# A change to a kernel

A Trainium2 kernel in raw Bass. Each change is traced through the code before it is run; then its result is given, and at the end why.

## The inputs

From the reference program:

~~~python
D_MODEL = 1024
BATCH = 1
SEQ = 1024
DEPTH = 1
DEC_BATCH = 1
DEC_SEQ = 32
PAST_LEN = 128
CHUNK = 64
D_POOL = 512
N_POOL_GROUPS = 4
POOL_GROUP = D_POOL // N_POOL_GROUPS
POOL_WINDOWS = (2, 4, 8, 16)
POOL_HIST = max(POOL_WINDOWS) - 1
D_CONV = 512
CONV_WIDTH = 31
CONV_HIST = CONV_WIDTH - 1
N_EXPERT_GROUPS = 4
EXPERTS_PER_GROUP = 8
TOP_K_INNER = 2
D_EXPERT = 256
IN_COLS = D_POOL + 2 * D_CONV + 2 * D_MODEL
RMS_EPS = 1e-6
LN_EPS = 1e-5
kernel_name = "gated_pool_conformer_hiermoe_stream"
_drawn_inputs = setup_inputs
def setup_inputs(seed: int = 0) -> dict:
    key = jax.random.key(seed)
    ks = jax.random.split(key, 24)
    n = lambda k, s, sc: jax.random.normal(k, s, jnp.float32) * sc
    G, E, F = N_EXPERT_GROUPS, EXPERTS_PER_GROUP, D_EXPERT
    return {
        'x_prompt': n(ks[0], (BATCH, SEQ, D_MODEL), 1.0),
        'x_sample': n(ks[1], (DEC_BATCH, DEC_SEQ, D_MODEL), 1.0),
        'state_pool': n(ks[2], (DEPTH, DEC_BATCH, POOL_HIST, D_POOL), 1.0),
        'state_conv': n(ks[3], (DEPTH, DEC_BATCH, CONV_HIST, D_CONV), 0.5),
        'g_mix': 1.0 + n(ks[4], (DEPTH, D_MODEL), 0.05),
        'w_in': n(ks[5], (DEPTH, D_MODEL, IN_COLS), D_MODEL ** -0.5),
        'w_pool_grp': n(ks[6], (DEPTH, N_POOL_GROUPS, POOL_GROUP, POOL_GROUP), POOL_GROUP ** -0.5),
        'pool_scale': 1.0 + n(ks[7], (DEPTH, D_POOL), 0.1),
        'w_pool_out': n(ks[8], (DEPTH, D_POOL, D_MODEL), D_POOL ** -0.5),
        'w_dw': n(ks[9], (DEPTH, CONV_WIDTH, D_CONV), CONV_WIDTH ** -0.5),
        'b_dw': n(ks[10], (DEPTH, D_CONV), 0.02),
        'ln_g': 1.0 + n(ks[11], (DEPTH, D_CONV), 0.05),
        'ln_b': n(ks[12], (DEPTH, D_CONV), 0.02),
        'w_conv_out': n(ks[13], (DEPTH, D_CONV, D_MODEL), D_CONV ** -0.5),
        'w_out': n(ks[14], (DEPTH, D_MODEL, D_MODEL), D_MODEL ** -0.5),
        'g_ffn': 1.0 + n(ks[15], (DEPTH, D_MODEL), 0.05),
        'w_rg': n(ks[16], (DEPTH, D_MODEL, G), D_MODEL ** -0.5),
        'b_rg': n(ks[17], (DEPTH, G), 0.01),
        'w_re': n(ks[18], (DEPTH, D_MODEL, G * E), D_MODEL ** -0.5),
        'b_re': n(ks[19], (DEPTH, G * E), 0.01),
        'w_gate': n(ks[20], (DEPTH, G, E, D_MODEL, F), D_MODEL ** -0.5),
        'w_up': n(ks[21], (DEPTH, G, E, D_MODEL, F), D_MODEL ** -0.5),
        'w_down': n(ks[22], (DEPTH, G, E, F, D_MODEL), F ** -0.5),
        'g_final': 1.0 + n(ks[23], (D_MODEL,), 0.05),
    }
def setup_inputs(seed=0):
    import zlib
    import numpy as np
    out = dict(_drawn_inputs(seed))
    spreads = {}
    factors = {'ln_b': 4.574, 'b_re': 3.455, 'b_rg': 5.94}
    for name, (base, spread) in spreads.items():
        noise = np.random.default_rng([zlib.crc32(name.encode()), seed]).standard_normal(out[name].shape)
        drawn = base * np.exp(spread * noise) if base else spread * noise
        out[name] = __import__('jax').numpy.asarray(drawn.astype(out[name].dtype))
    for name, factor in factors.items():
        out[name] = (out[name] * factor).astype(out[name].dtype)
    return out
~~~

## The kernel

This version passes the check below. Parts that the changes do not touch are left out, as marked.

~~~python
from contextlib import ExitStack
import concourse.bass as bass
from concourse import mybir
ACT = mybir.ActivationFunctionType
ALU = mybir.AluOpType
AX = mybir.AxisListType
F32 = mybir.dt.float32
F32R = mybir.dt.float32r
BF16 = mybir.dt.bfloat16
U32 = mybir.dt.uint32
I32 = mybir.dt.int32
P = 128
D = 1024
KD = D // P
# ... lines 15 to 17 left out
T = SEQ + DEC
# ... lines 19 to 21 left out
CH = T // 3
CHUNKS = 3
D_POOL = 512
D_CONV = 512
GR = D_POOL // P
PH = 15
CW = 31
HIST = CW - 1
UW = PH + SEQ + PH + DEC
VW = HIST + SEQ + HIST + DEC
CWID = SEQ + HIST + DEC
G = 4
E = 8
GE = G * E
F = 256
KF = F // P
NR = G + GE
CAP = 104
# ... lines 40 to 47 stand in the diff
EARLY = 6
BATCHES = ((0, EARLY), (EARLY, TILES))
WIDE = max(b - a for a, b in BATCHES)
RMS_EPS = 1e-6
LN_EPS = 1e-5
def build(nc, I, O):
    with ExitStack() as ctx:
        def sem(name):
            return ctx.enter_context(nc.semaphore(name))
        cursor = [16512]
        def region(nbytes):
            o = cursor[0]
            cursor[0] += (nbytes + 31) // 32 * 32
            assert cursor[0] <= 229344, cursor
            return o
        def at(name, shape, dt, offset):
            return nc.alloc_sbuf_tensor_at(name, shape, dt, offset=offset)
        def small(name, shape, dt=F32):
# ... lines 66 to 73 left out
        r_yp = region(2 * GR * T * 4)
        r_w = region(6 * KD * P * 4)
        r_s = region(2 * T * 4)
# ... lines 77 to 86 left out
        xs = at("xs", [P, XS, D], F32, r_yp)
        xn = at("xn", [P, XN, D], F32, r_yp + XS * D * 4)
        g_mix_b = at("g_mix_b", [P, D], F32, r_yp + (XS + XN) * D * 4)
        squares = at("squares", [P, D], F32, r_s)
        first_root = at("first_root", [P, 1], F32, r_s + 2 * D * 4)
        r_x = r_m + 30304
        W_AT = [(r_w + s * 4096, r_w + 12288 + s * 4096) for s in range(3)] + [(r_x, r_s + 4096)]
        w_raw = [at(f"w_raw{s}", [P, KD, P], F32, a) for s, (a, b) in enumerate(W_AT)]
        w_lo = [at(f"w_lo{s}", [P, KD, P], F32R, a) for s, (a, b) in enumerate(W_AT)]
        w_hi = [at(f"w_hi{s}", [P, KD, P], F32R, b) for s, (a, b) in enumerate(W_AT)]
# ... lines 97 to 103 left out
        assert 2 * UW * 4 <= 8704 and r_win + 8704 + T * 4 <= r_x
        d_hi = at("d_hi", [P, GR, T], F32R, r_yp)
        d_lo = at("d_lo", [P, GR, T], F32R, r_yp + GR * T * 4)
        y_hi = at("y_hi", [P, GR, T], F32R, r_yp)
        y_lo = at("y_lo", [P, GR, T], F32R, r_yp + GR * T * 4)
# ... lines 109 to 112 left out
        S = at("S", [P, 2, T], F32, r_s)
# ... lines 114 to 116 left out
        ln_pairs = at("ln_pairs", [P, 2, 2, LN_W], F32, r_s)
        ln_total = at("ln_total", [P, 2, LN_W], F32, r_s + 16 * LN_W)
        assert 24 * LN_W <= 2 * T * 4
        xr = at("xr", [P, 2, 512], F32, r_s)
        WO_AT = [[r_yp + q * 2 * T * 4 for q in range(4)], [r_uv + q * 8192 for q in range(4)]]
        wo_raw = [[at(f"wo_raw{h}{q}", [P, 2, 512], F32, o) for q, o in enumerate(WO_AT[h])] for h in range(2)]
        wo_lo = [[at(f"wo_lo{h}{q}", [P, 2, 512], F32R, o) for q, o in enumerate(WO_AT[h])] for h in range(2)]
        wo_hi = [[at(f"wo_hi{h}{q}", [P, 2, 512], F32R, o + 4096) for q, o in enumerate(WO_AT[h])] for h in range(2)]
        Gc = [at(f"Gc{j}", [P, T], F32, r_yp + (2 + j) * T * 4) for j in range(6)] + [S[:, 0, :], S[:, 1, :]]
# ... lines 126 to 136 left out
        h2 = at("h2", [P, 2, D], F32, r_w)
        h2T = at("h2T", [P, 2, KD, P], F32, r_w + 8192)
        g_ffn_b = at("g_ffn_b", [P, D], F32, r_w + 16384)
        w_r = at("w_r", [P, KD, NR], F32, r_w + 20480)
        b_r = at("b_r", [P, NR], F32, r_w + 21632)
        L = at("L", [P, TILES, NR], F32, r_w + 21792)
        squares2 = at("squares2", [P, D], F32, r_s + 4096)
# ... lines 144 to 168 left out
        assert cur[0] <= r_wo + 4096
        N9 = [P, TILES]
        nmax = const("nmax", [P, 1], start=r_s + 8192)
        np_f = const("np_f", [P, 1])
        swap = const("swap", N9)
        assert cur[0] <= r_s + 8448
        tg = const("tg", [P, WIDE, G], start=r_w + 23104)
        gm = const("gm", [P, WIDE])
        best = const("best", [P, TILES, E])
        at_best = const("at_best", [P, TILES, E], U32)
        pair = const("pair", [P, 2, WIDE])
        g_col = const("g_col", [P, KD])
        assert cur[0] <= r_w + 24576
        Ek = const("Ek", [P, 2, TILES, GE], start=r_yp + 28320)
        A = const("A", [P, TILES, GE], BF16)
        tmp = const("tmp", [P, 2, WIDE, GE])
        assert cur[0] <= r_yp + 32768
        slot_f = const("slot_f", [P, CAP], start=r_yp + 32768)
        rank = const("rank", [P, 2, TILES])
        gmax = const("gmax", N9)
        dg = const("dg", [P, TILES, G])
        zsum = const("zsum", N9)
        ex = const("ex", N9)
        den = const("den", N9)
        ge8 = const("ge8", [P, PASSES - 1])
        assert cur[0] <= r_yp + 33792
        slot_rows = const("slot_rows", [P, 2, TILES, 2, GE], BF16, start=r_uv + 32768)
        assert cur[0] <= r_yp
        w_off = [r_yp, r_h, r_h + 24576, r_uv]
        wgu = [at(f"wgu{u}", [P, 2, KD, F], F32, w_off[u]) for u in range(WB)]
# ... lines 199 to 210 stand in the diff
        act_out = at("act_out", [P, F], F32, r_w + 1024)
        AT_hi = at("AT_hi", [P, KF, P], F32R, r_w + 2048)
        AT_lo = at("AT_lo", [P, KF, P], F32R, r_w + 3072)
        end_AT = [at("end_AT_hi", [P, KF, P], F32R, r_h + 57344), at("end_AT_lo", [P, KF, P], F32R, r_h + 58368)]
        wdn_hi = [at("wdn_hi0", [P, D], F32R, r_w + 20480), at("wdn_hi1", [P, D], F32R, r_w + 12288)]
        end_hi = [at(f"end_hi{c}", [P, D], F32R, r_h + 49152 + c * 4096) for c in range(KF)]
        wdn_lo = [at(f"wdn_lo{u}", [P, KF, D], F32R, w_off[u] + 16384) for u in range(WB)]
        FIRST_AT = [r_yp + t * 4096 for t in range(4)] + [r_h + t * 4096 for t in range(4)] + [r_yp + 16384]
        SECOND_AT = [r_uv + t * 4096 for t in range(TILES - 1)] + [r_w + 4096]
        yy = [[at(f"yy{k}{t}", [P, D], F32, (FIRST_AT, SECOND_AT)[k][t]) for t in range(TILES)] for k in range(2)]
        wts = const("wts", [P, TILES, 2], start=r_h + 65536)
        g_idx = const("g_idx", [P, GE])
        wrap = const("wrap", [P, GE])
        found = const("found", [P, GE])
        s_idx = const("s_idx", [P, GE])
        g_now = const("g_now", [P, 4], U32)
        s_now = const("s_now", [P, WB], U32)
        np_i = const("np_i", [P, 2], I32)
        share = const("share", [P, TILES, 2])
        assert cur[0] <= r_m
        g_fin_b = at("g_fin_b", [P, D], F32, r_h + 61440)
        sq3 = at("sq3", [P, 2, D], F32, r_s)
        half_sums = at("half_sums", [P, 2], F32, r_s + 8192)
# ... lines 234 to 237 left out
        ps = ctx.enter_context(nc.psum_tensor("ps", [P, 8, 512], F32))
# ... lines 239 to 269 left out
        s_tail = sem("s_tail")
# ... lines 271 to 324 left out
        s_tx = sem("s_tx")
        s_xtA = sem("s_xtA")
        s_xtD = sem("s_xtD")
# ... lines 328 to 331 left out
        s_dnhi = sem("s_dnhi")
        s_dnlo = sem("s_dnlo")
        s_down = sem("s_down")
        s_yA = sem("s_yA")
        s_yD = sem("s_yD")
# ... lines 337 to 355 left out
        s_ys = [sem(f"s_ys{u}") for u in range(WB)]
# ... lines 357 to 363 left out
        def wait(eng, s, v):
            if not isinstance(v, int) or v > 0:
                eng.wait_ge(s, v)
# ... lines 367 to 388 left out
        def first(it):
            return isinstance(it, int) and it == 0
        def last(i, u):
            return isinstance(i, int) and i == GE // WB - 1 and u == WB - 1
        def ending(i, u):
            return isinstance(i, int) and i == GE // WB - 1 and u >= WB - 2
# ... lines 395 to 418 left out
        AT_PANEL = {p: m for m, p in enumerate(PANELS)}
# ... lines 420 to 428 left out
        EV_A = {p: i + 1 for i, p in enumerate(ev_A)}
        EV_D = {p: i + 1 for i, p in enumerate(ev_D)}
# ... lines 431 to 452 left out
        LAST_CO = NPAN - 1
        w_po_v = I["w_pool_out"][0].rearrange("(k p) m -> p k m", p=P)
        w_co_v = I["w_conv_out"][0].rearrange("(k p) m -> p k m", p=P)
        w_out_v = I["w_out"][0].rearrange("(k p) m -> p k m", p=P)
        M_TILES = [(0, 2), (2, 5), (5, TILES - 1)]
        def by_tile(j, a, b):
            return M[:, j, a * P:b * P].rearrange("p (t c) -> p t c", c=P)
        def m_ready(t):
            return KD - 1 + next(c + 1 for c in range(CHUNKS) if t < M_TILES[c][1] or c == CHUNKS - 1)
        TAIL = [8, 1, 3, 5, 0, 2, 4, 6, 7]
        SECOND_ORDER = [8, 1, 3, 0, 5, 2, 4, 6, 7]
        LN_PIECES = [(a, min(LN_W, CWID - a)) for a in range(0, CWID, LN_W)]
        END = TAIL[-1]
        ADDED = [t for t in TAIL[:-1] if t not in SUMMED]
        FIRST_ADDS = ADDED + [END]
        LEFT, RIGHT = slice(0, 512), slice(512, 1024)
        def total(t, n):
            return ps[:, t:t + 2, :].rearrange("p h d -> p (h d)") if t in SUMMED else x1[0:n, t, :]
# ... lines 471 to 477 stand in the diff
        RANK_BANK = (7, 3)
        FIND_BANK, FIND_AGAIN = 2, 4
        @block.sync
        def _(sp):
            def panel_load(m):
                s, K = slot_of(m), depth(m)
                if m > FIRST:
                    sp.wait_ge(s_mm, mm_count(slot_before(m), 2))
                sp.dma_start(w_raw[s][:, 0:K], panel_source(m)).then_inc(s_w[s], 16)
            def wo_load(h, q):
                sp.dma_start(wo_raw[h][q][:], w_out_v[:, 2 * q:2 * q + 2, h * 512:(h + 1) * 512]).then_inc(s_wo[h][q], 16)
            def residual_load(n):
                h, t = divmod(n, TILES)
                src, rows = x_rows(t)
                sp.dma_start(xr[0:rows, n % 2, :], src[:, h * 512:(h + 1) * 512]).then_inc(s_xr[n % 2], 16)
            for t in range(TILES):
                src, n = x_rows(t)
                if t >= XS:
# ... lines 496 to 501 left out
                if t == 5:
                    for q, v in enumerate(("b_dw", "ln_g", "ln_b", "pool_scale")):
# ... lines 504 to 548 left out
            def load(e, it, u, which, wait_used=True):
                parts = ((gate_v, wgu[u][:, 0], s_gp, PAIRS), (up_v, wgu[u][:, 1], s_gp, PAIRS), (down_v, wdn[u][:], s_down, 1))
                for n, (src, dst, s_used, each) in enumerate(parts):
                    if n not in which:
                        continue
                    if wait_used:
                        wait(sp, s_used, (it - WB + 1) * each)
                    s1 = src[e] if isinstance(e, int) else src[bass.ds(e, 1)].rearrange("a p k f -> (a p) k f")
# ... lines 557 to 559 left out
            for n in range(2 * TILES):
# ... lines 561 to 564 left out
                if h == 1 and t >= 2:
                    h2_store(t - 2)
                    for u, part in EARLY_LOADS[t]:
                        sp.wait_ge(s_o, TILES + 3 * u)
                        load(u * E, 0, u, (part,), False)
            h2_store(TILES - 2)
            load(2 * E, 0, 2, (2,), False)
            h2_store(TILES - 1)
            sp.wait_ge(s_o, 2 * TILES)
            load((WB - 1) * E, 0, WB - 1, (0, 1, 2), False)
            sp.wait_ge(s_sC, 2)
            for q, of in enumerate(("prompt", "sample")):
                sp.dma_start(O["new_conv_" + of][0, 0], ends_out[0:HIST, q, :]).then_inc(s_tail, 16)
                sp.dma_start(O["new_pool_" + of][0, 0], ends_out[HIST:HIST + PH, q, :]).then_inc(s_tail, 16)
            sp.wait_ge(s_xg[0], 16)
            for u in range(WB):
                load(u * E + 1, WB + u, u, (0, 1))
                if u > 0:
                    load((u - 1) * E + 1, WB + u - 1, u - 1, (2,))
            with sp.Fori(2, GE // WB) as i:
                for u in range(WB):
                    it = i * WB + u
                    load(u * E + i, it, u, (0, 1))
                    if u > 0:
                        load((u - 1) * E + i, it - 1, u - 1, (2,))
                    else:
                        load((WB - 1) * E + i - 1, it - 1, WB - 1, (2,))
# ... lines 592 to 595 left out
            with sp.If(n_pass > 1):
                with sp.Fori(1, n_pass) as p:
                    with sp.Fori(0, GE // WB) as i:
                        for u in range(WB):
                            load(u * E + i, p * GE + i * WB + u, u, (0, 1, 2))
# ... lines 601 to 603 left out
            for u in range(WB):
                sp.wait_ge(s_ys[u], more * (16 * (GE // WB)) + 16 * (GE // WB - 1))
            for t in range(4):
                rows_back(0, t, s_yf)
            sp.wait_ge(s_tx, n_pass * (2 * GE))
# ... lines 609 to 611 left out
            for u in range(WB):
                sp.wait_ge(s_ys[u], n_pass * (16 * (GE // WB)))
            for t in SECOND_ORDER:
                rows_back(1, t, s_yy[t])
            for i, t in enumerate(TAIL[:-1]):
                store(i, t)
            for h, cols in enumerate((LEFT, RIGHT)):
# ... lines 619 to 621 left out
            sp.wait_ge(s_tail, 64)
        @block.gpsimd
        def _(pool):
# ... lines 625 to 670 left out
            def x1_times_g(t, h):
                n = P if t < TILES - 1 else LAST
                pool.wait_ge(s_res, h * TILES + t + 1)
                cols = slice(h * 512, (h + 1) * 512)
# ... lines 675 to 706 left out
            def scatter(p, i, u):
                it = p * GE + i * WB + u
                pool.wait_ge(s_yA, it + 1)
                pool.wait_ge(s_yD, it + 1)
                pool.reg_add(s_bound, pool.zero_reg, 2 * T - 1)
                pool.indirect_dma_start(out=YK, out_offset=bass.IndirectOffsetOnAxis(ap=s_now[0:CAP, u:u + 1], axis=0),
                                        in_=Y[u][0:CAP, :], in_offset=None,
                                        bounds_check=s_bound, oob_is_err=False).then_inc(s_ys[u], 16)
# ... lines 715 to 733 left out
        def _(act):
            def h_hi_copy(t):
                n = P if t < TILES - 1 else LAST
                act.wait_ge(s_xT, t + 1)
                for q in range(2):
                    a = act.activation(h_hi[:, 4 * q:4 * q + 4, t * P:t * P + n], turned(t, q, n), ACT.Copy)
                a.then_inc(s_hhi, 1)
            def split_hi(m):
                s, K = slot_of(m), depth(m)
                act.wait_ge(s_w[s], 16 * load_count(m))
                act.activation(w_hi[s][:, 0:K], w_raw[s][:, 0:K], ACT.Copy).then_inc(s_whi, 1)
# ... lines 745 to 751 left out
            for t in range(TILES):
# ... lines 753 to 760 left out
                if t == 6:
                    act.wait_ge(s_ident, 2)
                    grow(V, 0, 0, 0, HIST, ACT.Copy)
                if t == 8:
                    grow(U, GR - 1, 2, 0, PH, ACT.Copy)
                    grow(V, 0, 0, 1, HIST, ACT.Copy)
# ... lines 767 to 777 left out
            act.activation(grp_hi[:], grp_raw[:], ACT.Copy).then_inc(s_grphi, 1)
            grow(U, GR - 1, 2, 1, PH, ACT.Copy)
            grow(V, 0, 0, 2, HIST, ACT.Sigmoid)
            grow(U, GR - 1, 2, 2, PH, ACT.Copy)
            def diff_hi(n):
                g = GR - 1 - n
                act.wait_ge(s_diff, n + 1)
                act.activation(d_hi[:, g, :], diff[:], ACT.Copy).then_inc(s_dhi, 1)
            def group_hi(i):
                g, c = GRP[i]
                act.wait_ge(s_grp, i + 1)
                act.activation(y_hi[:, g, c * CH:(c + 1) * CH], ps[:, 6 + i % 2, 0:CH], ACT.Copy,
# ... lines 790 to 793 left out
            def evict(m, c):
# ... lines 795 to 797 left out
                elif kind == "u":
                    grow(U, j, m, c, PH, ACT.Copy)
# ... lines 800 to 807 left out
            def ln_square(p):
                a, w = LN_PIECES[p]
                act.wait_ge(s_cen, p + 1)
                wait(act, s_qsum, p)
                act.activation(ln_sq[:, :, 0:w], C[:, :, a:a + w], ACT.Square).then_inc(s_csq, 1)
            def ln_root(p):
                w = LN_PIECES[p][1]
                act.wait_ge(s_var, p + 1)
                wait(act, s_norm, p)
# ... lines 817 to 826 left out
            def m_hi(j):
                act.wait_ge(s_madd, 3 * (j + 1))
                act.activation(m_parts[:, 0, j], by_tile(j, 0, TILES - 1), ACT.Copy)
                act.activation(m_parts_end[:, 0, j], M[:, j, FULL:T], ACT.Copy).then_inc(s_mhi, 1)
            def wo_split_hi(h, q):
                act.wait_ge(s_wo[h][q], 16)
                act.activation(wo_hi[h][q][:], wo_raw[h][q][:], ACT.Copy).then_inc(s_wohi, 1)
# ... lines 834 to 882 left out
            for c in range(CHUNKS):
                act.wait_ge(s_madd, 3 * (KD - 1) + c + 1)
                a, b = M_TILES[c]
                op = act.activation(m_parts[:, 0, KD - 1, a:b], by_tile(KD - 1, a, b), ACT.Copy)
                if c == CHUNKS - 1:
                    op = act.activation(m_parts_end[:, 0, KD - 1], M[:, KD - 1, FULL:T], ACT.Copy)
# ... lines 889 to 891 left out
            def h2_turned(t):
                n = P if t < TILES - 1 else LAST
                act.wait_ge(s_h2T, t + 1)
                wait(act, s_lg, t - 1)
                for q in range(2):
                    src = ps[:, 4 + q, :].rearrange("p (k t) -> p k t", k=4)[:, :, 0:n]
                    a = act.activation(h2T[:, t % 2, 4 * q:4 * q + 4, 0:n], src, ACT.Copy)
                a.then_inc(s_h2c, 1)
            def h2_scaled(t):
# ... lines 901 to 903 left out
                act.activation(h2[0:n, t % 2, :], h2[0:n, t % 2, :], ACT.Copy, scale=rstd[0:n, t:t + 1]).then_inc(s_h2e, 1)
            def rows_low(q):
                lo, hi = BATCHES[q]
                for k in range(2):
                    act.wait_ge(s_ek, 2 * q + k + 1)
                    act.activation(slot_rows[:, k, lo:hi, 1], Ek[:, k, lo:hi], ACT.Copy, scale=row_lo[:]).then_inc(s_lo, 1)
            for t in range(TILES):
# ... lines 911 to 914 left out
                wait(act, s_sq2, t)
# ... lines 916 to 924 left out
            def gate_hi(it, u, loads, j):
                act.wait_ge(s_wl[u], 32 * loads)
                wait(act, s_gp, (it - 1) * PAIRS + j + 1)
                act.activation(wgu_hi[j][:], wgu[u][:, :, PIECES[j], :], ACT.Copy).then_inc(s_gh, 1)
            act.wait_ge(s_h2st[1], 16 * (TILES // 2))
            act.wait_ge(s_lg, TILES)
            for j in range(PAIRS):
                act.wait_ge(s_wl[0], 32)
                act.activation(wgu_hi[j][:], wgu[0][:, :, PIECES[j], :], ACT.Copy).then_inc(s_gh, 1)
            rows_low(1)
            act.wait_ge(s_sT, 1)
            for q in range(2):
                op = act.activation(ends_out[:, q, :], ps[0:HIST + PH, 4 + 2 * q, :], ACT.Copy)
            op.then_inc(s_sC, 1)
            def exponentials():
                act.wait_ge(s_ra, 1)
                act.activation(dg[:], dg[:], ACT.Exp).then_inc(s_re, 1)
                act.wait_ge(s_ra, 2)
# ... lines 943 to 957 stand in the diff
                act.wait_ge(s_tact, it + 1)
                if out is AT_hi:
# ... lines 960 to 976 stand in the diff
                if last(i, u):
                    act.wait_ge(s_tx, 2 * it + 2)
                    down_hi(p, i, u, end_hi)
                act.wait_ge(s_gp, (it + 1) * PAIRS)
                wait(act, s_prod, it)
                act.activation(sg[0:CAP, :], ps[0:CAP, 2 + b, 0:F], ACT.Silu).then_inc(s_sg, 1)
                if not last(i, u):
                    x_turned(it + 1)
                    for j in range(AHEAD, PAIRS):
                        gate_hi(it + 1, (u + 1) % WB, p * (GE // WB) + i + (u + 1) // WB + 1, j)
                if last(i, u):
# ... lines 988 to 1000 stand in the diff
            def one(p):
                if not isinstance(p, int):
                    for j in range(PAIRS):
                        gate_hi(p * GE, 0, p * (GE // WB) + 1, j)
                x_turned(p * GE)
                if isinstance(p, int):
                    exponentials()
# ... lines 1008 to 1014 stand in the diff
                    for q, t in enumerate(SUMMED):
                        act.activation(w_diag[:, q, k, :], ident[:], ACT.Copy, scale=wts[:, t, k:k + 1]).then_inc(s_wd, 1)
                act.activation(end_diag[:], ident[:], ACT.Copy, scale=wts[:, END, 1:2]).then_inc(s_wd, 1)
                act.activation(sumsq[:, 0:1], eps_rms[:], ACT.Sqrt)
                for i, t in enumerate(TAIL[:-1]):
                    n = P if t < TILES - 1 else LAST
                    if t in SUMMED:
                        act.wait_ge(s_ps, SUMMED.index(t) + 1)
                    else:
                        act.wait_ge(s_fa, ADDED.index(t) + 1)
                    wait(act, s_fq, i - 1)
                    act.activation(sq3[0:n, i % 2, :], total(t, n), ACT.Square, accum_out=sumsq[0:n, t:t + 1]).then_inc(s_fq, 1)
                    act.wait_ge(s_fq, i + 1)
                    act.activation(rstd[0:n, t:t + 1], sumsq[0:n, t:t + 1], ACT.Sqrt, scale=1.0 / D,
                                   bias=eps_rms[0:n, :]).then_inc(s_fs, 1)
                act.wait_ge(s_fa, len(ADDED) + 1)
                act.activation(sq3[:, 0, LEFT], x1[:, END, LEFT], ACT.Square, accum_out=half_sums[:, 0:1]).then_inc(s_fq, 1)
                act.wait_ge(s_ps, len(SUMMED) + 1)
# ... lines 1033 to 1037 left out
        def _(dve):
# ... lines 1039 to 1178 left out
            halves = [0]
            def ln_add(src, q, w, s_done):
                dve.tensor_tensor(ln_pairs[:, q, :, 0:w], src[:, 0:2], src[:, 2:4], ALU.add).then_inc(s_half, 1)
                halves[0] += 1
                dve.wait_ge(s_half, halves[0])
                dve.tensor_tensor(ln_total[:, q, 0:w], ln_pairs[:, q, 0, 0:w], ln_pairs[:, q, 1, 0:w], ALU.add).then_inc(s_done, 1)
            def ln_mean_sum(p):
# ... lines 1186 to 1189 left out
                wait(dve, s_mean, p)
                ln_add(C[:, :, a:a + w], 0, w, s_csum)
            def ln_square_sum(p):
                w = LN_PIECES[p][1]
                dve.wait_ge(s_csq, p + 1)
                wait(dve, s_var, p)
# ... lines 1196 to 1311 left out
            def h2_tile(t):
                dve.wait_ge(s_rs2, t + 1)
                wait(dve, s_h2st[t % 2], 16 * (t // 2))
# ... lines 1315 to 1332 left out
            def choose(q):
# ... lines 1334 to 1346 left out
                chain(dve.scalar_tensor_tensor(out=only.rearrange("p t (g e) -> p t g e", g=G),
                                               in0=tgb.unsqueeze(3).to_broadcast((P, nb, G, E)), scalar=-1.0e30, in1=le,
# ... lines 1349 to 1422 left out
                dve.tensor_tensor(ex[:], best[:, :, 1], best[:, :, 0], ALU.subtract).then_inc(s_ra, 1)
                dve.wait_ge(s_cnt, 1)
                chain(dve.tensor_reduce(nmax[:], ps[:, 5, 0:GE], AX.X, ALU.max))
                chain(dve.tensor_tensor(ge8[:], nmax[:].to_broadcast((P, PASSES - 1)), thr[:], ALU.is_gt))
                chain(dve.tensor_reduce(np_f[:], ge8[:], AX.X, ALU.add))
                dve.tensor_scalar(np_i[:, 1:2], np_f[:], 0.0, None, ALU.add)
                dve.tensor_scalar(np_i[:, 0:1], np_f[:], 1.0, None, ALU.add).then_inc(s_np, 1)
                dve.wait_ge(s_re, 2)
                chain(dve.tensor_reduce(zsum[:], dg[:], AX.X, ALU.add))
                chain(dve.tensor_scalar(den[:], ex[:], 1.0, None, ALU.add))
                chain(dve.tensor_tensor(den[:], den[:], zsum[:], ALU.mult))
                dve.scalar_tensor_tensor(out=share[:, :, 0], in0=swap[:], scalar=0.5, in1=ex[:], op0=ALU.is_lt, op1=ALU.max)
                dve.tensor_tensor(share[:, :, 1], swap[:], ex[:], ALU.max)
                chain(dve.reciprocal(den[:], den[:]))
                chain(dve.tensor_tensor(wts[:], share[:], den[:].unsqueeze(2).to_broadcast((P, TILES, 2)), ALU.mult))
            def gate_lo(it, u, j):
                dve.wait_ge(s_gh, it * PAIRS + j + 1)
                dve.tensor_tensor(wgu_lo[u][:, :, PIECES[j], :], wgu[u][:, :, PIECES[j], :], wgu_hi[j][:].bitcast(F32),
# ... lines 1441 to 1452 stand in the diff
                return ap[0:rows, e:e + 1] if isinstance(e, int) else ap[0:rows, bass.ds(e, 1)]
# ... lines 1454 to 1473 stand in the diff
                it = p * GE + i * WB + u
                b = u % 2
                if not (isinstance(i, int) and i == GE // WB - 1):
                    g_column(u * E + i + 1, u)
                if last(i, u):
                    down_lo(it, u, end_hi)
                dve.wait_ge(s_sg, it + 1)
                wait(dve, s_tact, it)
                dve.tensor_tensor(act_out[0:CAP, :], sg[0:CAP, :], ps[0:CAP, 2 + b, F:2 * F], ALU.mult).then_inc(s_prod, 1)
                nu = (u + 1) % WB
                if not last(i, u):
                    x_turned(it + 1)
                    for j in range(AHEAD, PAIRS):
                        gate_lo(it + 1, nu, j)
                if last(i, u):
                    dve.wait_ge(s_tx, 2 * it)
# ... lines 1490 to 1499 stand in the diff
                    for j in range(AHEAD):
                        gate_lo(it + 2, (u + 2) % WB, j)
            def one(p):
                step_no = [0]
                def prep(op):
                    step_no[0] += 1
                    op.then_inc(s_prep, 1)
                    dve.wait_ge(s_prep, p * PREP + step_no[0])
                if not isinstance(p, int):
                    for k in range(2):
                        placed(k, 0, TILES).then_inc(s_where, 1)
                dve.wait_ge(s_rows, p + 1)
                if isinstance(p, int):
                    dve.wait_ge(s_ct, 2)
                slots = ps[0:CAP, FIND_BANK if isinstance(p, int) else FIND_AGAIN, 0:4 * GE]
                parts = slots.rearrange("p (h e) -> p e h", h=4)
                by_group = parts.rearrange("p (g e) h -> p g e h", g=G)
                offset = 0.0 if isinstance(p, int) else TOP
                if isinstance(p, int):
                    with nc.allow_low_precision(reason="row numbers are whole numbers below 4096"):
                        dve.tensor_reduce(g_now[0:CAP, 0:WB], by_group[:, :, 0, :], AX.X, ALU.add).then_inc(s_gc, WB)
                prep(dve.tensor_reduce(found[0:CAP], parts, AX.X, ALU.add))
                prep(dve.tensor_scalar(wrap[0:CAP], found[0:CAP], TOP - offset, pad_add[0:CAP, :], ALU.is_ge, ALU.mult))
                prep(dve.scalar_tensor_tensor(out=g_idx[0:CAP], in0=found[0:CAP], scalar=offset, in1=wrap[0:CAP],
                                              op0=ALU.add, op1=ALU.add))
                if not isinstance(p, int):
                    dve.tensor_copy(g_now[0:CAP, 0:WB], g_idx[0:CAP].rearrange("p (g e) -> p g e", g=G)[:, :, 0]).then_inc(s_gc, WB)
                prep(dve.tensor_scalar(s_idx[0:CAP], found[0:CAP], 2.0, 2.0 * offset, ALU.mult, ALU.add))
                prep(dve.tensor_reduce(wrap[0:CAP], slots[:, 2 * GE:4 * GE].rearrange("p (h e) -> p e h", h=2), AX.X, ALU.add))
                prep(dve.scalar_tensor_tensor(out=s_idx[0:CAP], in0=wrap[0:CAP], scalar=0.0, in1=s_idx[0:CAP],
                                              op0=ALU.is_lt, op1=ALU.add))
                prep(dve.tensor_scalar(rank[:], rank[:], -float(CAP), None, ALU.add))
                if isinstance(p, int):
                    dve.wait_ge(s_cnt, 1)
                for j in range(PAIRS):
                    gate_lo(p * GE, 0, j)
                x_turned(p * GE)
                if isinstance(p, int):
                    passes_and_weights()
# ... lines 1539 to 1545 stand in the diff
            def add_expert(t, k, cols, s_done):
                n = rows_of(t)
                dve.scalar_tensor_tensor(out=x1[0:n, t, cols], in0=yy[k][t][0:n, cols], scalar=wts[0:n, t, k:k + 1],
                                         in1=x1[0:n, t, cols], op0=ALU.mult, op1=ALU.add).then_inc(s_done, 1)
            def add_first(t):
                dve.wait_ge(s_yf, 16 * TILES)
                add_expert(t, 0, slice(0, D), s_f1)
            def add_second(t):
                dve.wait_ge(s_yy[t], 16)
                dve.wait_ge(s_f1, FIRST_ADDS.index(t) + 1)
                add_expert(t, 1, LEFT if t == END else slice(0, D), s_fa)
            def finish(t):
                i, n = TAIL.index(t), rows_of(t)
                dve.wait_ge(s_fs, i + 1)
                dve.reciprocal(rstd[0:n, t:t + 1], rstd[0:n, t:t + 1]).then_inc(s_fr, 1)
                dve.wait_ge(s_fr, i + 1)
                dve.scalar_tensor_tensor(out=x1[0:n, t, :], in0=total(t, n), scalar=rstd[0:n, t:t + 1],
                                         in1=g_fin_b[0:n, :], op0=ALU.mult, op1=ALU.mult).then_inc(s_fo, 1)
# ... lines 1564 to 1590 left out
        def _(pe):
            def product(m, c, hi, lo):
                s, K = slot_of(m), depth(m)
                for k in range(K):
                    for q, (a, r) in enumerate(((w_hi, hi), (w_hi, lo), (w_lo, hi))):
# ... lines 1596 to 1644 left out
            def grouped(i):
# ... lines 1646 to 1653 left out
                for q, (a, r) in enumerate(((grp_hi, d_hi), (grp_hi, d_lo), (grp_lo, d_hi))):
                    op = pe.matmul(ps[:, 6 + i % 2, 0:CH], a[:, g, :], r[:, g, c * CH:(c + 1) * CH], start=(q == 0), stop=(q == 2))
                op.then_inc(s_grp, 1)
            def mean(p):
                w = LN_PIECES[p][1]
                pe.wait_ge(s_csum, p + 1)
                wait(pe, s_cen, p)
                pe.matmul(ps[:, 6, 0:w], ln_mean[:], ln_total[:, 0, 0:w], start=True, stop=True).then_inc(s_mean, 1)
            def variance(p):
                w = LN_PIECES[p][1]
                pe.wait_ge(s_qsum, p + 1)
                wait(pe, s_lstd, p)
# ... lines 1666 to 1689 left out
            def h2_turn(t):
                n = P if t < TILES - 1 else LAST
                pe.wait_ge(s_res, TILES + t + 1)
                wait(pe, s_h2c, t)
# ... lines 1694 to 1697 left out
            def logits(t):
# ... lines 1699 to 1702 left out
                wait(pe, s_lrow, t)
# ... lines 1704 to 1735 left out
            def out_part(n, ks):
                h, t = divmod(n, TILES)
                for k in ks:
# ... lines 1739 to 1746 left out
                    else:
                        o = 2 * KD * FULL + k * 2 * LAST
                        both = hT[:, o:o + P]
                        terms = ((both, wo_hi), (both, wo_lo))
                    for q, (a, w) in enumerate(terms):
# ... lines 1752 to 1778 left out
            logits(TILES - 2)
            h2_turn(TILES - 1)
            ranks_before()
            logits(TILES - 1)
            find(0)
            pe.wait_ge(s_lrow, TILES)
            pe.wait_ge(s_sC, 1)
            for q in range(2):
                for g in range(GR):
                    m = pe.transpose(ps[0:HIST + PH, 4 + 2 * q, g * P:(g + 1) * P], ends[:, q, g, :], ident[:])
            m.then_inc(s_sT, 1)
            keep_running(0, 1)
            ranks(1)
            keep_running(0, 3)
            find(1).then_inc(s_rows, 1)
            for t in range(TILES):
                m = pe.matmul(ps[:, 5, 0:GE], one_b[:], A[:, t, :], start=(t == 0), stop=(t == TILES - 1))
            m.then_inc(s_cnt, 1)
# ... lines 1797 to 1804 stand in the diff
                    if c % 4 == 3:
                        m.then_inc(s_tx, 1)
            def act_turn(it, u):
                pe.wait_ge(s_prod, it + 1)
                turned_in = act_out[0:CAP, :].rearrange("r (p c) -> r c p", c=KF)
                for c in range(KF):
                    m = pe.transpose(ps[:, 2 + u % 2, c * P:c * P + CAP], turned_in[:, c, :], ident[0:CAP, 0:CAP])
                m.then_inc(s_tact, 1)
            def down(it, u, halves, turned, columns=(0, 1)):
                A_hi, A_lo = turned
                b = u % 2
                pe.wait_ge(s_act, it + 1)
                wait(pe, s_yA, it - 1)
                wait(pe, s_yD, it - 1)
                pe.wait_ge(s_dnlo, it + 1)
                for h in columns:
                    cols = slice(h * 512, (h + 1) * 512)
                    for c in range(KF):
                        for q, (a, w) in enumerate(((A_hi, halves[c][:, cols]), (A_lo, halves[c][:, cols]),
                                                    (A_hi, wdn_lo[u][:, c, cols]))):
                            m = pe.matmul(ps[0:CAP, 4 + 2 * b + h, :], a[:, c, 0:CAP], w, start=(c + q == 0),
                                          stop=(c == KF - 1 and q == 2))
                if columns[-1] == 1:
                    m.then_inc(s_down, 1)
            def step(p, i, u):
                it = p * GE + i * WB + u
                b = u % 2
# ... lines 1832 to 1851 stand in the diff
                if last(i, u):
                    down(it - 1, u - 1, wdn_hi, (AT_hi, AT_lo), (0,))
                    act_turn(it, u)
                    down(it - 1, u - 1, wdn_hi, (AT_hi, AT_lo), (1,))
                else:
                    if not (isinstance(i, int) and i == 0 and u == 0):
                        down(it - 1, (u - 1) % WB, wdn_hi, (AT_hi, AT_lo))
                    act_turn(it, u)
            def one(p):
                if isinstance(p, int):
                    keep_running(0, 14)
                else:
                    wait(pe, s_yA, p * GE)
                    for k in range(2):
                        pe.wait_ge(s_where, 2 * p + 2 + k + 1)
                        for t in range(TILES):
                            m = pe.matmul(ps[0:CAP, FIND_AGAIN, 2 * k * GE:2 * (k + 1) * GE], where[:, k, t, :],
                                          slot_rows[:, k, t].rearrange("p h e -> p (h e)"),
# ... lines 1870 to 1873 left out
                n = pass_count(pe) if isinstance(p, int) else None
# ... lines 1875 to 1890 left out
            def tail(passes):
                residual(0)
                residual(2)
                pe.wait_ge(s_yA, passes * GE)
                pe.wait_ge(s_yD, passes * GE)
# ... lines 1896 to 1929 left out
~~~

## The check

Each version is built for the chip and then run in the instruction-level simulator with its race detector on. The run must end, and the outputs must be finite and agree with the reference within bounds. A version can fail by a data race, a semaphore race, a deadlock, NaN or inf, wrong values, a read of memory that it has not written, or a refusal by the build. The simulator fills memory that was never written with NaN and refuses most reads of bytes that still belong to an earlier tile.

## Change 1, to the kernel above

~~~diff
--- before.py
+++ after.py
@@ -40,8 +40,7 @@
 PASSES = (T + CAP - 1) // CAP
 TOP = 2048.0
 WB = 4
-WHOLE = 1
-PIECES = [slice(c, min(c + 2, KD)) for c in range(WHOLE, KD, 2)]
+PIECES = [slice(c, c + 2) for c in range(0, KD, 2)]
 PAIRS = len(PIECES)
 AHEAD = 2
 SUMMED = (0, 2, 4, 6)
@@ -199,12 +198,10 @@
         wdn = [at(f"wdn{u}", [P, KF, D], F32, w_off[u] + 16384) for u in range(WB)]
         X = at("X", [P, 4, D], F32, r_h + 49152)
         Y = [at(f"Y{u}", [P, D], F32, o) for u, o in enumerate((r_uv + 24576, r_uv + 28672, r_s + 4352, r_wo))]
-        XT = at("XT", [P, WHOLE, P], F32, r_yp + 24576)
-        XT_hi = at("XT_hi", [P, KD - WHOLE, P], F32R, r_yp + 24576 + WHOLE * P * 4)
-        XT_lo = at("XT_lo", [P, KD - WHOLE, P], F32R, r_yp + 24576 + KD * P * 4)
-        assert 24576 + (2 * KD - WHOLE) * P * 4 <= 32768
+        XT_hi = at("XT_hi", [P, KD, P], F32R, r_yp + 24576)
+        XT_lo = at("XT_lo", [P, KD, P], F32R, r_yp + 28672)
         wgu_lo = [at(f"wgu_lo{u}", [P, 2, KD, F], F32R, w_off[u]) for u in range(WB)]
-        wgu_hi = [at(f"wgu_hi{j}", [P, 2, 2, F], F32R, (r_w + 4096, r_w + 8192, r_s, r_w + 16384)[j])[:, :, 0:PIECES[j].stop - PIECES[j].start]
+        wgu_hi = [at(f"wgu_hi{j}", [P, 2, 2, F], F32R, (r_w + 4096, r_w + 8192, r_s, r_w + 16384)[j])
                   for j in range(PAIRS)]
         where = at("where", [P, 2, TILES, CAP], BF16, r_yp + 24576)
         sg = at("sg", [P, F], F32, r_w)
@@ -471,7 +468,7 @@
         def act_turned(u):
             return ps[:, 2 + u % 2, 0:KF * P].rearrange("p (c t) -> p c t", c=KF)[:, :, 0:CAP]
         def split_chunks(rows=P):
-            return ps[:, 0:2, :].rearrange("p b (c t) -> p (b c) t", c=4)[:, WHOLE:KD, 0:CAP]
+            return ps[:, 0:2, :].rearrange("p b (c t) -> p (b c) t", c=4)[:, :, 0:CAP]
         BIAS, LN_G, LN_B, SCALE = 0, GR, 2 * GR, 3 * GR
         AT_TAPS, AT_CONV, AT_VECS = PH, PH + CW, PH + CW + HIST
         PREP = 7
@@ -943,15 +940,12 @@
                 act.activation(ex[:], ex[:], ACT.Exp).then_inc(s_re, 1)
                 act.activation(sumsq[:, 0:1], eps_rms[:], ACT.Silu)
             def x_turned(it):
-                act.wait_ge(s_tx, 2 * it + 1)
+                if first(it):
+                    for n, part in enumerate(PIECES):
+                        act.wait_ge(s_tx, n // 2 + 1)
+                        act.activation(XT_hi[:, part, 0:CAP], split_chunks()[:, part], ACT.Copy).then_inc(s_xtA, 1)
+                    return
                 wait(act, s_gp, it * PAIRS)
-                act.activation(XT[:, :, 0:CAP], ps[:, 0, :].rearrange("p (c t) -> p c t", c=4)[:, 0:WHOLE, 0:CAP],
-                               ACT.Copy).then_inc(s_xtA, 1)
-                if first(it):
-                    act.activation(XT_hi[:, 0:4 - WHOLE, 0:CAP], split_chunks()[:, 0:4 - WHOLE], ACT.Copy).then_inc(s_xtA, 1)
-                    act.wait_ge(s_tx, 2 * it + 2)
-                    act.activation(XT_hi[:, 4 - WHOLE:, 0:CAP], split_chunks()[:, 4 - WHOLE:], ACT.Copy).then_inc(s_xtA, 1)
-                    return
                 act.wait_ge(s_tx, 2 * it + 2)
                 act.activation(XT_hi[:, :, 0:CAP], split_chunks(), ACT.Copy).then_inc(s_xtA, 1)
             def at_hi(u, it, out):
@@ -960,17 +954,20 @@
                     wait(act, s_down, it)
                 act.activation(out[:, :, 0:CAP], act_turned(u), ACT.Copy).then_inc(s_athi, 1)
             n_pass = []
-            def y_out(it, u, uses):
+            def y_out(it, u, uses, shared):
                 act.wait_ge(s_down, it + 1)
                 wait(act, s_ys[u], 16 * uses)
                 if isinstance(it, int) and it == 0:
                     act.wait_ge(s_tail, 64)
-                act.activation(Y[u][0:CAP, 0:512], ps[0:CAP, 4 + 2 * (u % 2), :], ACT.Copy).then_inc(s_yA, 1)
+                b = 4 + 2 * (u % 2)
+                if shared:
+                    act.activation(Y[u][0:CAP, 0:512], ps[0:CAP, b, :], ACT.Copy).then_inc(s_yA, 1)
+                else:
+                    act.activation(Y[u][0:CAP, :].rearrange("p (h d) -> p h d", h=2), ps[0:CAP, b:b + 2, :], ACT.Copy).then_inc(s_yA, 1)
             def down_hi(p, i, u, halves):
                 act.wait_ge(s_wn[u], 16 * (p * (GE // WB) + i + 1))
                 for c in range(KF):
-                    op = act.activation(halves[c][:], wdn[u][:, c, :], ACT.Copy)
-                op.then_inc(s_dnhi, 1)
+                    act.activation(halves[c][:], wdn[u][:, c, :], ACT.Copy).then_inc(s_dnhi, 1)
             def step(p, i, u):
                 it = p * GE + i * WB + u
                 b = u % 2
@@ -988,13 +985,14 @@
                     at_hi(u, it, end_AT[0])
                 if last(i, u) and isinstance(p, int):
                     n_pass.append(pass_count(act))
-                if not (isinstance(i, int) and i == 0 and u == 0):
-                    y_out(it - 1, (u - 1) % WB, p * (GE // WB) + i + (u - 1) // WB)
-                if not last(i, u):
+                if last(i, u):
+                    y_out(it - 1, (u - 1) % WB, p * (GE // WB) + i + (u - 1) // WB, True)
+                else:
                     at_hi(u, it, AT_hi)
-                if not last(i, u):
                     wait(act, s_down, it)
                     down_hi(p, i, u, wdn_hi)
+                    if not (isinstance(i, int) and i == 0 and u == 0):
+                        y_out(it - 1, (u - 1) % WB, p * (GE // WB) + i + (u - 1) // WB, False)
                 if not ending(i, u):
                     for j in range(AHEAD):
                         gate_hi(it + 2, (u + 2) % WB, p * (GE // WB) + i + (u + 2) // WB + 1, j)
@@ -1008,7 +1006,7 @@
                 for j in range(AHEAD):
                     gate_hi(p * GE + 1, 1, p * (GE // WB) + 1, j)
                 groups(act, step, p)
-                y_out(p * GE + GE - 1, WB - 1, (p + 1) * (GE // WB) - 1)
+                y_out(p * GE + GE - 1, WB - 1, (p + 1) * (GE // WB) - 1, True)
                 return n_pass[0]
             def tail(passes):
                 for k in range(2):
@@ -1441,12 +1439,12 @@
                                   ALU.subtract).then_inc(s_gl, 1)
             def x_turned(it):
                 if first(it):
-                    for n, part in enumerate((slice(0, 4 - WHOLE), slice(4 - WHOLE, KD - WHOLE))):
-                        dve.wait_ge(s_xtA, n + 2)
+                    for n, part in enumerate(PIECES):
+                        dve.wait_ge(s_xtA, n + 1)
                         dve.tensor_tensor(XT_lo[:, part, 0:CAP], split_chunks()[:, part], XT_hi[:, part, 0:CAP].bitcast(F32),
                                           ALU.subtract).then_inc(s_xtD, 1)
                     return
-                dve.wait_ge(s_xtA, 2 * it + 3)
+                dve.wait_ge(s_xtA, PAIRS + it)
                 wait(dve, s_gp, it * PAIRS)
                 dve.tensor_tensor(XT_lo[:, :, 0:CAP], split_chunks(), XT_hi[:, :, 0:CAP].bitcast(F32), ALU.subtract).then_inc(s_xtD, 1)
             def column(ap, e, rows=CAP):
@@ -1454,20 +1452,21 @@
             def g_column(e, u):
                 dve.tensor_copy(g_now[:, u:u + 1], column(g_idx, e, P)).then_inc(s_gc, 1)
             n_pass = []
-            def y_out(it, u, uses, e):
+            def y_out(it, u, uses, e, shared):
+                wait(dve, s_ys[u], 16 * uses)
+                if not shared:
+                    dve.tensor_copy(s_now[0:CAP, u:u + 1], column(s_idx, e)).then_inc(s_yD, 1)
+                    return
+                dve.tensor_copy(s_now[0:CAP, u:u + 1], column(s_idx, e))
                 dve.wait_ge(s_down, it + 1)
-                wait(dve, s_ys[u], 16 * uses)
-                if isinstance(it, int) and it == 0:
-                    dve.wait_ge(s_tail, 64)
-                dve.tensor_copy(s_now[0:CAP, u:u + 1], column(s_idx, e))
                 dve.tensor_copy(Y[u][0:CAP, 512:1024], ps[0:CAP, 5 + 2 * (u % 2), :]).then_inc(s_yD, 1)
             def at_lo(u, it, parts):
                 dve.wait_ge(s_athi, it + 1)
                 dve.tensor_tensor(parts[1][:, :, 0:CAP], act_turned(u), parts[0][:, :, 0:CAP].bitcast(F32),
                                   ALU.subtract).then_inc(s_act, 1)
             def down_lo(it, u, halves):
-                dve.wait_ge(s_dnhi, it + 1)
                 for c in range(KF):
+                    dve.wait_ge(s_dnhi, it * KF + c + 1)
                     op = dve.tensor_tensor(wdn_lo[u][:, c, :], wdn[u][:, c, :], halves[c][:].bitcast(F32), ALU.subtract)
                 op.then_inc(s_dnlo, 1)
             def step(p, i, u):
@@ -1490,10 +1489,11 @@
                     at_lo(u, it, end_AT)
                 if last(i, u) and isinstance(p, int):
                     n_pass.append(pass_count(dve))
-                if not (isinstance(i, int) and i == 0 and u == 0):
-                    y_out(it - 1, (u - 1) % WB, p * (GE // WB) + i + (u - 1) // WB, (u - 1) * E + i if u > 0 else (WB - 1) * E + i - 1)
                 if not last(i, u):
                     at_lo(u, it, (AT_hi, AT_lo))
+                if not (isinstance(i, int) and i == 0 and u == 0):
+                    y_out(it - 1, (u - 1) % WB, p * (GE // WB) + i + (u - 1) // WB, (u - 1) * E + i if u > 0 else (WB - 1) * E + i - 1,
+                          last(i, u))
                 if not last(i, u):
                     down_lo(it, u, wdn_hi)
                 if not ending(i, u):
@@ -1539,7 +1539,7 @@
                 for j in range(AHEAD):
                     gate_lo(p * GE + 1, 1, j)
                 groups(dve, step, p)
-                y_out(p * GE + GE - 1, WB - 1, (p + 1) * (GE // WB) - 1, GE - 1)
+                y_out(p * GE + GE - 1, WB - 1, (p + 1) * (GE // WB) - 1, GE - 1, True)
                 return n_pass[0]
             def rows_of(t):
                 return P if t < TILES - 1 else LAST
@@ -1797,8 +1797,8 @@
             def x_turn(it, u, quarter):
                 pe.wait_ge(s_xg[u], 16 * (quarter + 1))
                 if not first(it):
-                    pe.wait_ge(s_xtA, 2 * it + 1)
-                    pe.wait_ge(s_xtD, it + 1)
+                    pe.wait_ge(s_xtA, PAIRS + it - 1)
+                    pe.wait_ge(s_xtD, PAIRS + it - 1)
                 for c in range(KD):
                     r = P if c == 0 else CAP
                     m = pe.transpose(ps[:, c // 4, (c % 4) * P:(c % 4) * P + r], X[0:r, u, c * P:(c + 1) * P], ident[0:r, 0:r])
@@ -1832,20 +1832,18 @@
                 both = ps[0:CAP, 2 + b, :].rearrange("p (h f) -> p h f", h=2)
                 if isinstance(i, int) and i == 0 and u == 0:
                     pe.wait_ge(s_prep, (p + 1) * PREP)
-                pe.wait_ge(s_xtA, 1 if first(it) else 2 * it + 2)
+                pe.wait_ge(s_xtA, 1 if first(it) else PAIRS + it)
                 wait(pe, s_act, it - 1)
                 pe.wait_ge(s_wl[u], 32 * (p * (GE // WB) + i + 1))
-                for c in range(WHOLE):
-                    pe.matmul(both, XT[:, c, 0:CAP], wgu[u][:, :, c, :], start=(c == 0), stop=False)
-                pe.wait_ge(s_xtD, 1 if first(it) else it + 2)
+                pe.wait_ge(s_xtD, 1 if first(it) else PAIRS + it)
                 for j in range(PAIRS):
-                    if first(it) and j == 1:
-                        pe.wait_ge(s_xtD, 2)
+                    if first(it) and j > 0:
+                        pe.wait_ge(s_xtD, j + 1)
                     pe.wait_ge(s_gl, it * PAIRS + j + 1)
                     for k, c in enumerate(range(PIECES[j].start, PIECES[j].stop)):
                         for q, (a, w) in enumerate(((XT_hi, wgu_hi[j][:, :, k, :]), (XT_lo, wgu_hi[j][:, :, k, :]),
                                                     (XT_hi, wgu_lo[u][:, :, c, :]))):
-                            m = pe.matmul(both, a[:, c - WHOLE, 0:CAP], w, start=(c + q == 0), stop=(c == KD - 1 and q == 2))
+                            m = pe.matmul(both, a[:, c, 0:CAP], w, start=(c + q == 0), stop=(c == KD - 1 and q == 2))
                     m.then_inc(s_gp, 1)
                 if not last(i, u):
                     x_turn(it + 1, (u + 1) % WB, p * (GE // WB) + i + (u + 1) // WB)
~~~

### Trace

1. The hunks, in order.
- `PIECES` becomes 0:2, 2:4, 4:6, 6:8. `WHOLE` goes.
- `XT` goes. `XT_hi` and `XT_lo` have 8 chunks, at r_yp+24576 and r_yp+28672. `wgu_hi[3]` is unsliced.
- `split_chunks` covers chunks 0 to 7 of banks 0 and 1.
- ACT `x_turned`: four `s_xtA` increments for it=0, one for each later it.
- ACT `y_out` gets `shared`. Unshared, it copies both banks. `down_hi` increments `s_dnhi` per c.
- ACT `step`: `at_hi`, `down_hi`, then `y_out`.
- DVE `x_turned`: new counts. DVE `y_out`: unshared writes only `s_now`, and the `s_tail` wait goes. `down_lo` waits per c. In `step`, `at_lo` precedes `y_out`.
- PE: `x_turn` and `step` waits change, the fp32 chunk-0 matmul goes, and all chunks use three terms.

2. PAIRS. The old range(1,8,2) gave four pieces, and the new range(0,8,2) gives four. Every `s_gp`, `s_gh` and `s_gl` count stays 4 per it.

3. Bytes. A chunk is 128*4 = 512 bytes. XT_hi spans 24576..28672, and its last chunk is at 28160 as before. XT_lo spans 28672..32768. Its new last chunk is 32256..32672 in use. `slot_f` starts at 32768, so it is untouched. Below it, Ek is 28320..30624, A 30624..31200, and tmp 31200..32736 (2*6*32*4 = 1536). The new bytes fall in tmp alone, which the old XT_lo already overlapped up to 32256. A is read by PE for the counts; DVE passes `dve.wait_ge(s_cnt, 1)` before `x_turned(0)`. The uses of tmp are in left-out lines.

4. `wgu_hi[3]` is 4096 bytes at r_w+16384, ending at 20480 where `wdn_hi0` starts. `wdn_hi1` ends at 16384. `wgu_hi[2]` ends at r_s+4096 and Y[2] starts at r_s+4352. Before the experts, `g_ffn_b` held r_w+16384; the old slice already wrote into both of its halves, after `act.wait_ge(s_lg, TILES)`.

5. `s_xtA` by hand. it=0 gives 1,2,3,4; it=1 gives 5; it=31 gives 35. DVE waits for `PAIRS + it`: 5 at it=1, 35 at it=31. PE `x_turn(1)` waits for 4 on both semaphores, so both readers of banks 0 and 1 for it=0 have finished. `x_turn(2)` waits for 5. PE `step(1)` waits for 5 and 5. In a second pass it=32 gives 36 = 4+32. An int plus a register expression already appears in `(u - 1) * E + i`. The counts agree.

6. First trip. ACT waits for s_tx 1,1,2,2 over parts 0:2, 2:4 (bank 0) and 4:6, 6:8 (bank 1); PE increments at c=3 and c=7. PE waits for s_xtD 1, then j+1 for j=1..3, and each DVE part followed the ACT part. `start=(c + q == 0)` now fires at chunk 0, XT_hi, the first matmul on that bank, and stop comes at c=7, q=2. Every chunk of X and of the weights appears once in each of three terms.

7. Can ACT and DVE read one bank together there? After `s_xtA` = 1, DVE may read part 0 in bank 0 while ACT reads part 1 in bank 0; bank 1 likewise for parts 2 and 3. The old parts kept each bank to one engine at a time. Nothing orders this pair. The Trainium skill's PSUM page counts reads against reads as a collision on the chip. The bytes are disjoint and both are reads, so no data dependence breaks. Against an actual overlap, DVE first runs four `gate_lo` pieces, though that is timing, not order. Whether the race detector reports two reads is not shown; this stays an open risk.

8. Waits lost on DVE. The unshared `y_out(it-1)` no longer waits for `s_down`. Can `at_lo(it)` overwrite AT_lo while `down(it-1)` reads it? DVE waits for `s_athi` it+1, and ACT's `at_hi` on AT_hi first has `wait(act, s_down, it)`, so down(it-1) is complete. For the last it the target is end_AT, not AT_lo.

9. `s_now[:, u]`. It is written after `wait(dve, s_ys[u], 16 * uses)`, so the earlier scatter of that slot has finished. Scatter waits for both s_yA and s_yD; s_yD covers `s_now`, and s_yA covers all of Y where `y_out` is unshared. ACT awaits `s_down` and `s_ys` before Y. At it=0 ACT keeps `act.wait_ge(s_tail, 64)`; DVE writes Y only for it=30 and 31, behind `s_ys`, hence behind earlier ACT writes.

10. Banks 4 to 7. `down(k)` waits for s_yA and s_yD at k-1. For k=2, s_yA >= 1 means ACT read banks 4 and 5 of it=0. An early s_yD is harmless, since DVE does not read those banks. For it=32, s_yD >= 31 covers DVE's shared read of bank 5 at it=30. `FIND_AGAIN` is bank 4, read only by ACT, and PE waits for s_yA at p*GE. Both sides of ACT's two-bank copy are [104, 2, 512] fp32, which is legal.

11. `s_dnhi`. There are two increments per it, and DVE waits for it*2+1 and it*2+2. At it=31 these are 63 and 64, from the end_hi copies. ACT rewrites `wdn_hi` only after s_down reaches it, and `down` waits for `s_dnlo`, so DVE's reads have also finished.

12. Is there a cycle? In step 1, PE `down(0)` needs s_act 1, s_dnlo 1, and no y counts. Then `act_turn(1)`, ACT `at_hi(1)` (s_down 1), `down_hi(1)`, `y_out(0)`, scatter(0). In a middle trip, `down(9)` needs s_yA 9, that is y_out(8), issued in ACT step 9 after `down_hi(9)`, which needs s_down 9 = down(8) and the weight load. But `down(9)` is issued in PE step 10, so no loop forms. At the end, step 31 does `down(30)` in two halves; ACT's shared y_out(30) waits for s_down 31, which follows column 1, and y_out(31) comes after the groups.

13. Does ACT's later `y_out` starve Pool? The old `y_out(it-1)` also came after `x_turned(it+1)`, and what was inserted ahead of it, `at_hi` and `down_hi`, needs PE, DVE and the weight load, none of which needs scatter(it-1) in the printed lines. Pool's own order is left out.

14. Weighing. The counts, bytes and orders close. The riskiest new access is ACT's two-bank read in `y_out`, closed by PE's `wait(pe, s_yA, it - 1)`. The one unclosed point is the read-read sharing of banks 0 and 1 at it=0, possible rather than certain, with no value at stake. The forecast is a pass; a data race report on those banks is the main alternative.

Verdict before the run: it passes the check (chance of passing: 68 in 100).

### Result

The version failed with a data race.

~~~text
PsumBankConflict: PSUM bank conflict (core 0): DVE READ(ps) and the earlier Activation READ(ps) both use PSUM bank 0, partitions 0-31, and nothing orders them: the earlier instruction is Activation instruction #281 and engine DVE is only synchronized with Activation instructions through #280.
Prior Instruction I-1626 : ACT Activation wait:S[s_tx]>=1 out=[dt.float32r@XT_hi_186_set+256:[[1024, 128], [128, 2], [1, 104]]] in=[dt.float32@ps_set+256:[[4096, 128], [128, 2], [1, 104]], 0, 1, 0] func=ActivationFunctionType.Copy  update:S[s_xtA]++1
Current Instruction I-4166 : DVE TensorTensor wait:S[s_xtA]>=1 out=[dt.float32r@XT_lo_187_set:[[1024, 128], [128, 2], [1, 104]]] in=[dt.float32@ps_set:[[4096, 128], [128, 2], [1, 104]], dt.float32@XT_hi_186_set:[[1024, 128], [128, 2], [1, 104]]] op=AluOpType.subtract  update:S[s_xtD]++1
~~~

## Trying a fix

Step 7 found this: at `s_xtA` 1 the DVE reads part 0 of bank 0, unordered with Activation #281, reading part 1. Parts 2 and 3 repeat it in bank 1. The DVE's wait must count both copies of a bank; PE's order and `PIECES` can stay.

~~~diff
--- before.py
+++ after.py
@@ -1441,5 +1441,5 @@
                 if first(it):
                     for n, part in enumerate(PIECES):
-                        dve.wait_ge(s_xtA, n + 1)
+                        dve.wait_ge(s_xtA, 2 * (n // 2) + 2)
                         dve.tensor_tensor(XT_lo[:, part, 0:CAP], split_chunks()[:, part], XT_hi[:, part, 0:CAP].bitcast(F32),
                                           ALU.subtract).then_inc(s_xtD, 1)
~~~

The DVE waits become 2, 2, 4, 4, so each bank's two Activation reads end before the DVE reads it. Activation needs only `s_tx` for its four copies, so no cycle forms, and every count stays. `x_turn(1)` still awaits 4 on both semaphores. The remaining risk is a hidden fault, such as the wider `XT_lo` over `tmp`, whose users are left out, or the moved `y_out`; the printed orders close, so a pass is likelier. Chance of passing: 86 in 100.

The patched version passed the check.

The run confirms that DVE waits of 2, 2, 4 and 4 on `s_xtA` are enough for this check; the patched version was not run on a chip. The patch cures the fault: each wait now counts both ACT copies of the bank. It gives up only the overlap of DVE's first subtraction in a bank with ACT's second copy there. The four pieces, the wider `XT_lo` and the later `y_out` stay.

## Why change 1 failed

The Trainium skill's PSUM page gives the deciding rule: two engines on one bank and quadrant must be ordered, reads against reads included, whether or not the bytes differ. Before the change, DVE's waits of `n + 2` protected these lines, since each came after ACT's last read of the bank. A chip is exposed too: if the accesses overlap, the page gives `PSUM_COLLISION` and mostly wrong data for the readers.

The trace in hindsight. Step 7 found the exact pair, and cited the page that counts reads against reads. It then reasoned from disjoint bytes and left the point open, and step 14 ranked it as "possible rather than certain, with no value at stake". The missing order was certain from the code; only an actual overlap in time is possible rather than certain. Values are at stake too, since the same page says that colliding readers mostly get wrong data. The detector judges by ordering, so the four `gate_lo` pieces in front of DVE's read give no protection.

Step 12 has a slip as well: `wait(pe, s_yA, it - 1)` makes `down(9)` wait for `s_yA` 8, that is y_out(7), not for 9 and y_out(8). The need is weaker, so its finding of no loop stands. Step 10's "read only by ACT" holds for the expert outputs in bank 4 alone, because in later passes DVE reads `slots` from `FIND_AGAIN`.

The patched version keeps the four pieces and closes the gap that step 7 named, with the wait on DVE's side alone.

To carry over. When a handoff between two engines through PSUM is cut into finer pieces, map each piece to its bank and quadrants, and check that each access by one engine is ordered before or after every access of the other engine to the same bank and quadrant. Here that meant a wait that covers ACT's last read of the bank. Unordered reads of one bank and quadrant count as a conflict even when their bytes differ.
